# A change to a kernel

A Trainium2 kernel in Tile. Each change is traced through the code before it is run; then its result is given, and at the end why.

## The inputs

From the reference program:

~~~python
D_MODEL = 1024
BATCH = 1
SEQ = 1024
DEPTH = 1
GRID_W = 64
CTX_LEN = 256
N_HEADS_NA = 8
HEAD_DIM_NA = 64
WIN_H = 8
WIN_W = 16
NA_QCOLS = 16
NA_KCOLS = 32
N_HEADS_MLA = 8
MLA_Q_RANK = 768
MLA_KV_RANK = 256
MLA_NOPE_DIM = 64
MLA_ROPE_DIM = 32
MLA_V_DIM = 64
D_FF = 2816
ROPE_BASE = 10000.0
RMS_EPS = 1e-6
ATTN_QBLOCK = 128
N_MOD = 9
HALF_STEP = 0.5
NA_WIDTH = N_HEADS_NA * HEAD_DIM_NA
MLA_QK_DIM = MLA_NOPE_DIM + MLA_ROPE_DIM
IN_SPLITS = (NA_WIDTH, 2 * NA_WIDTH, 3 * NA_WIDTH, 3 * NA_WIDTH + MLA_Q_RANK,
             3 * NA_WIDTH + MLA_Q_RANK + MLA_KV_RANK,
             3 * NA_WIDTH + MLA_Q_RANK + MLA_KV_RANK + MLA_ROPE_DIM)
IN_COLS = IN_SPLITS[-1] + 2 * D_MODEL
kernel_name = 'hybrid_natten_mla_macaron_block'
_drawn_inputs = setup_inputs
def setup_inputs(seed: int = 0) -> dict:
    key = jax.random.key(seed)
    ks = jax.random.split(key, 24)
    nrm = lambda k, shape, s: jax.random.normal(k, shape, jnp.float32) * s
    D = D_MODEL
    return {
        'x': nrm(ks[0], (BATCH, SEQ, D), 1.0),
        'c': nrm(ks[1], (BATCH, D), 1.0),
        'ctx': nrm(ks[2], (BATCH, CTX_LEN, D), 1.0),
        'c_ctx': nrm(ks[3], (D,), 1.0),
        'w_ada': nrm(ks[4], (DEPTH, D, N_MOD * D), 0.5 * D ** -0.5),
        'b_ada': nrm(ks[5], (DEPTH, N_MOD * D), 0.02),
        'norm_g': 1.0 + nrm(ks[6], (DEPTH, 6, D), 0.02),
        'ffn1_w1': nrm(ks[7], (DEPTH, D, D_FF), D ** -0.5),
        'ffn1_w3': nrm(ks[8], (DEPTH, D, D_FF), D ** -0.5),
        'ffn1_w2': nrm(ks[9], (DEPTH, D_FF, D), D_FF ** -0.5),
        'w_in': nrm(ks[10], (DEPTH, D, IN_COLS), D ** -0.5),
        'b_gate': nrm(ks[11], (DEPTH, 2 * D), 0.1),
        'g_q_lora': 1.0 + nrm(ks[12], (DEPTH, MLA_Q_RANK), 0.02),
        'g_kv_lora': 1.0 + nrm(ks[13], (DEPTH, MLA_KV_RANK), 0.02),
        'w_uq': nrm(ks[14], (DEPTH, MLA_Q_RANK, N_HEADS_MLA * MLA_QK_DIM), MLA_Q_RANK ** -0.5),
        'w_ukv': nrm(ks[15], (DEPTH, MLA_KV_RANK, N_HEADS_MLA * (MLA_NOPE_DIM + MLA_V_DIM)), MLA_KV_RANK ** -0.5),
        'rpb': nrm(ks[16], (DEPTH, N_HEADS_NA, 2 * WIN_H - 1, 2 * WIN_W - 1), 0.1),
        'w_o_na': nrm(ks[17], (DEPTH, NA_WIDTH, D), NA_WIDTH ** -0.5),
        'w_o_mla': nrm(ks[18], (DEPTH, N_HEADS_MLA * MLA_V_DIM, D), (N_HEADS_MLA * MLA_V_DIM) ** -0.5),
        'w_out': nrm(ks[19], (DEPTH, D, D), D ** -0.5),
        'ffn2_w1': nrm(ks[20], (DEPTH, D, D_FF), D ** -0.5),
        'ffn2_w3': nrm(ks[21], (DEPTH, D, D_FF), D ** -0.5),
        'ffn2_w2': nrm(ks[22], (DEPTH, D_FF, D), D_FF ** -0.5),
    }
def setup_inputs(seed=0):
    import zlib
    import numpy as np
    out = dict(_drawn_inputs(seed))
    spreads = {}
    factors = {'norm_g': 5.431, 'b_gate': 5.141, 'g_q_lora': 8.0, 'g_kv_lora': 8.0, 'rpb': 8.0}
    for name, (base, spread) in spreads.items():
        noise = np.random.default_rng([zlib.crc32(name.encode()), seed]).standard_normal(out[name].shape)
        drawn = base * np.exp(spread * noise) if base else spread * noise
        out[name] = jnp.asarray(drawn.astype(out[name].dtype))
    for name, factor in factors.items():
        out[name] = (out[name] * factor).astype(out[name].dtype)
    return out
~~~

## The kernel

This version passes the check below.

~~~python
from contextlib import ExitStack
from itertools import chain
import concourse.bass as bass
import concourse.tile as tile
from concourse import mybir
from concourse._compat import with_exitstack
F32 = mybir.dt.float32
F32R = mybir.dt.float32r
BF16 = mybir.dt.bfloat16
AF = mybir.ActivationFunctionType
ALU = mybir.AluOpType
AX = mybir.AxisListType
P = 128
D = 1024
DFF = 2816
NF = DFF // P
NLAT = 1024
NCTX = 256
KD = D // P
NH = 8
QR = 768
QK = 96
EPS = 1e-6
MS = QK ** -0.5
GN = 14
NEG = -3.0e38
FMIN = -3.4028235e38
KSTART = (0, 8, 24, 32)
BVAR = (0, 1, 1, 2)
CHUNKS = ((0, 512), (512, 512), (1024, 256))
def f32(ap):
    return ap.bitcast(F32)
@with_exitstack
def hybrid_block(ctx: ExitStack, tc: tile.TileContext, a: dict, out: bass.AP):
    nc = tc.nc
    PSUM = bass.MemoryType.PSUM
    DRAM = bass.MemoryType.DRAM
    cp = ctx.enter_context(tc.tile_pool(name="consts", bufs=1))
    up = ctx.enter_context(tc.tile_pool(name="units", bufs=32))
    wp = ctx.enter_context(tc.tile_pool(name="weights", bufs=12))
    rp = ctx.enter_context(tc.tile_pool(name="raw", bufs=2))
    t2p = ctx.enter_context(tc.tile_pool(name="half", bufs=8))
    sp = ctx.enter_context(tc.tile_pool(name="stats", bufs=12))
    ps = ctx.enter_context(tc.tile_pool(name="ps", bufs=1, space=PSUM))
    dp = ctx.enter_context(tc.tile_pool(name="scratch", bufs=1, space=DRAM))
    count = [0]
    def nm(s):
        count[0] += 1
        return f"{s}_{count[0]}"
    def U(dt=F32):
        return up.tile([P, 1024], dt, tag="u", name=nm("u"))
    def W(dt=F32R):
        return wp.tile([P, 1024], dt, tag="w", name=nm("w"))
    def RAW():
        return rp.tile([P, 1024], F32, tag="r", name=nm("r"))
    def T2(dt=F32, n=512):
        return t2p.tile([P, n], dt, tag="t", name=nm("t"))
    def ST(n=1):
        return sp.tile([P, n], F32, tag=f"st{n}", name=nm("st"))
    def DR(shape):
        n = nm("d")
        return dp.tile(shape, F32, tag=n, name=n)
    PBUFS = {"s": 3, "m": 3, "v": 2}
    def PB(tag):
        return ps.tile([P, 512], F32, tag=tag, name=nm(tag), bufs=PBUFS[tag])
    turn = [0]
    def PA():
        turn[0] += 1
        return PB(("m", "s")[turn[0] % 2])
    last_load = [None]
    def ld(dst, src):
        i = nc.sync.dma_start(dst, src)
        if last_load[0] is not None:
            tc.add_manual_dep(
                i.ins,
                last_load[0],
                mybir.DependencyInfo(mybir.DependencyClass.NoSync, mybir.DependencyReason.DATA),
                reason="loads in order",
            )
        last_load[0] = i.ins.name
        return i
    def store(dst, src):
        return nc.sync.dma_start(dst, src)
    def const(name, shape, src=None, dt=F32):
        t = cp.tile(shape, dt, tag=name, name=name)
        if src is not None:
            ld(t, src)
        return t
    pinned = [False]
    def pin(i):
        if pinned[0]:
            tc.keep_in_program_order(i)
        return i
    def mmul(o, s, m, start, stop):
        return pin(nc.tensor.matmul(o, s, m, start=start, stop=stop))
    def turn_(o, x, i):
        return pin(nc.tensor.transpose(o, x, i))
    def mm3(o, s, m, start, stop):
        mmul(o, s[0], m[0], start=start, stop=False)
        mmul(o, s[0], m[1], start=False, stop=False)
        mmul(o, s[1], m[0], start=False, stop=stop)
    def split(src, pool_tile=None, n=1024):
        hi = (pool_tile or W)(F32R)
        lo = (pool_tile or W)(F32R)
        nc.scalar.copy(hi[:, :n], src)
        nc.vector.tensor_tensor(lo[:, :n], src, f32(hi[:, :n]), op=ALU.subtract)
        return hi, lo
    def load_split(src, n=1024, pool_tile=None, raw=None):
        r = (raw or RAW)()
        ld(r[:, :n], src)
        return split(r[:, :n], pool_tile, n)
    cT = const("cT", [P, KD, 2])
    ident = const("ident", [P, P])
    bada = const("bada", [P, 9, KD])
    ng = const("ng", [P, 6, KD])
    gqkv = const("gqkv", [P, 8])
    bg = const("bg", [P, 16])
    head = [U() for _ in range(4)]
    for t, x in enumerate(head):
        ld(x, a["x"][t * P:(t + 1) * P, :])
        if t == 1:
            ld(cT, a["cT"])
            ld(ident, a["ident"])
    mhalf = const("mhalf", [P, 2])
    nc.gpsimd.memset(mhalf, -0.5)
    sc = const("sc", [P, KD, 32])
    nc.gpsimd.memset(sc, 0.0)
    nc.scalar.activation(sc[:, :, 0:2], cT, AF.Silu)
    mod = [const(f"mod{m}", [P, 2, KD]) for m in range(9)]
    class Ada:
        def __init__(self, m):
            self.m = m
            self.bank = PB("v")
        def step(self, k, raw):
            r = raw()
            ld(r, a["wada"][k * P:(k + 1) * P, self.m * D:(self.m + 1) * D])
            for g in range(4):
                mmul(self.bank[32 * g:32 * g + 32, :256], sc[:, k, :], r[:, g * 256:(g + 1) * 256],
                                 start=(k == 0), stop=(k == KD - 1))
        def end(self):
            rows = T2()
            nc.vector.tensor_copy(rows[:, :256], self.bank[:, :256])
            pt = PB("v").rearrange("p (t g c) -> p t g c", t=4, c=32)
            for t in range(2):
                turn_(pt[:, t, :, :], rows[:, t * P:(t + 1) * P], ident)
            b = bada[:, self.m, :].rearrange("p (g t) -> p g t", t=2)
            for v in range(2):
                nc.vector.tensor_tensor(mod[self.m][:, v, :].rearrange("p (g t) -> p g t", t=2),
                                        pt[:, 0:2, :, v].rearrange("p t g -> p g t"), b, op=ALU.add)
    def scale_col(name, m, g, nv):
        t = const(name, [P, 2, KD])
        for v in range(nv):
            nc.vector.scalar_tensor_tensor(t[:, v, :], mod[m][:, v, :], 1.0, ng[:, g, :], op0=ALU.add, op1=ALU.mult)
        return t
    def gate_rows(m, g, v, weight):
        col = ST(8)
        nc.vector.scalar_tensor_tensor(col, mod[m][:, v, :], float(weight), ng[:, g, :], op0=ALU.mult, op1=ALU.mult)
        row = U()
        for h in range(2):
            pb = PB("s")
            for k in range(4):
                turn_(pb[:, k * P:(k + 1) * P], col[:, 4 * h + k:4 * h + k + 1].to_broadcast([P, P]), ident)
            nc.scalar.copy(row[:, h * 512:(h + 1) * 512], pb)
        return row
    def rstd(src, n):
        junk = T2(BF16, 1024)
        ss = ST()
        nc.scalar.activation(junk[:, :n], src, AF.Square, accum_out=ss)
        r = ST()
        nc.gpsimd.tensor_scalar(ss, ss, 1.0 / n, EPS, op0=ALU.mult, op1=ALU.add)
        nc.gpsimd.tensor_tensor(r, ss, mhalf[:, 0:1], op=ALU.pow)
        return r
    class Hid:
        def __init__(self, chunks):
            self.t = {}
            for ci in chunks:
                n = CHUNKS[ci][1]
                kk = 1024 // n
                for hl in range(2):
                    us = [U(F32R) for _ in range(KD // kk)]
                    for k in range(KD):
                        self.t[ci, k, hl] = us[k // kk][:, (k % kk) * n:(k % kk + 1) * n]
        def get(self, ci, k, lo=0, n=None):
            n = CHUNKS[ci][1] if n is None else n
            return [self.t[ci, k, hl][:, lo:lo + n] for hl in range(2)]
    flip = [0]
    def modulate(h, ci, xs, acol, scol, v, bank=None):
        for _ in modulated(h, ci, xs, acol, scol, v, bank or PA):
            pass
    def modulated(h, ci, xs, acol, scol, v, bank):
        n = len(xs) * P
        for k in range(KD):
            pb = bank()
            for i, x in enumerate(xs):
                turn_(pb[:, i * P:(i + 1) * P], x[:, k * P:(k + 1) * P], ident)
            hi, lo = h.get(ci, k)
            t = T2()
            nc.scalar.activation(t[:, :n], pb[:, :n], AF.Identity, bias=scol[:, v, k:k + 1], scale=acol[:, v, k:k + 1])
            nc.vector.tensor_copy(hi, t[:, :n])
            flip[0] += 1
            e = nc.gpsimd if flip[0] % 2 else nc.vector
            e.tensor_tensor(lo, t[:, :n], f32(hi), op=ALU.subtract)
            yield
    def residual(y, r_src, grow, eng=None):
        xr = U()
        ld(xr, r_src)
        r = rstd(y, D)
        nc.vector.scalar_tensor_tensor(y, y, r, grow, op0=ALU.mult, op1=ALU.mult)
        (eng or nc.gpsimd).tensor_tensor(y, y, xr, op=ALU.add)
        return xr
    late = []
    def normal_later(y, xr, dst, last):
        late.append((y, xr, dst))
        while len(late) > (0 if last else 1):
            y, xr, dst = late.pop(0)
            r = rstd(y, D)
            nc.vector.tensor_scalar(xr, y, r, None, op0=ALU.mult)
            dst.append(xr)
    def swiglu(h, groups, w1, w3, w2, hooks, done, ws):
        ys = {}
        def up(f, ci):
            if f not in ws:
                ws[f] = [load_split(x[f]) for x in (w1, w3, w2)]
            wa, wb, wc = ws[f]
            n = CHUNKS[ci][1]
            pa, pb = PB("m"), PB("m")
            for w, o in ((wa, pa), (wb, pb)):
                for k in range(KD):
                    mm3(o[:, :n], [x[:, k * P:(k + 1) * P] for x in w], h.get(ci, k), k == 0, k == KD - 1)
            g = T2()
            nc.scalar.activation(g[:, :n], pa[:, :n], AF.Silu)
            nc.vector.tensor_tensor(g[:, :n], g[:, :n], pb[:, :n], op=ALU.mult)
            ghi, glo = T2(F32R), T2(F32R)
            nc.scalar.copy(ghi[:, :n], g[:, :n])
            nc.vector.tensor_tensor(glo[:, :n], g[:, :n], f32(ghi[:, :n]), op=ALU.subtract)
            return (ghi, glo), wc
        def down(ci, fs, gw, between=None):
            between = between and between()
            for i in range(CHUNKS[ci][1] // P):
                t = CHUNKS[ci][0] // P + i
                if fs[0] == 0:
                    ys[t] = U()
                for e in range(2):
                    c = slice(e * 512, (e + 1) * 512)
                    pd = PB("s")
                    for x, (g, w) in enumerate(gw):
                        mm3(pd, [y[:, i * P:(i + 1) * P] for y in g], [y[:, c] for y in w], x == 0, x == len(gw) - 1)
                    if fs[0] == 0:
                        nc.scalar.copy(ys[t][:, c], pd)
                    else:
                        nc.vector.tensor_tensor(ys[t][:, c], ys[t][:, c], pd, op=ALU.add)
                    if between:
                        next(between, None)
                if fs[-1] == NF - 1:
                    done(t, ys[t])
        prev = None
        for gi, (ci, fs) in enumerate(groups):
            gw = []
            for x, f in enumerate(fs):
                gw.append(up(f, ci))
                if x == 0 and prev is not None:
                    for hook in hooks.get(("down", ci, f), ()):
                        hook()
                    down(*prev, between=hooks.get(("within", ci, f)))
                for hook in hooks.get((f, ci), ()):
                    hook()
            prev = (ci, fs, gw)
        down(*prev)
    def order(chunks):
        g = [(ci, (0, 1)) for ci in chunks]
        g += [(ci, (f,)) for f in range(2, NF - 2) for ci in chunks]
        return g + [(ci, (NF - 2, NF - 1)) for ci in chunks]
    xin = lambda t: a["x"][t * P:(t + 1) * P, :] if t < 8 else a["ctx"][(t - 8) * P:(t - 7) * P, :]
    xs0 = {}
    def first(ci):
        xs0[ci] = []
        for t in range(CHUNKS[ci][0] // P, sum(CHUNKS[ci]) // P):
            x = head[t] if t < 4 else U()
            if t > 3:
                ld(x, xin(t))
            r = rstd(x, D)
            nc.vector.tensor_scalar(x, x, r, None, op0=ALU.mult)
            xs0[ci].append(x)
    def first_mod(ci):
        modulate(h1, ci, xs0[ci], a0, mod[0], int(ci == 2))
    first(0)
    for m in (1, 0):
        ad = Ada(m)
        for k in range(KD):
            ad.step(k, U)
        if m == 1:
            ld(bada, a["bada"])
            ld(ng, a["ng"])
        ad.end()
    w0 = {0: [load_split(a[x][0], raw=U) for x in ("f1w1", "f1w3")]}
    ld(gqkv, a["gqkv"])
    ld(bg, a["bg"])
    a0 = scale_col("a0", 1, 0, 2)
    h1 = Hid((0, 1, 2))
    first_mod(0)
    w0[1] = [load_split(a[x][1], raw=U) for x in ("f1w1", "f1w3")]
    first(1)
    for f in range(2):
        w0[f].append(load_split(a["f1w2"][f], raw=U))
    x1s = DR([NLAT, D])
    cols = {}
    cur = [None]
    hooks = {}
    def ada_step(m, k):
        if k == 0:
            cur[0] = Ada(m)
        cur[0].step(k, RAW)
        if k == KD - 1:
            cur[0].end()
            if m == 4:
                cols["a1"] = scale_col("a1", 4, 2, 2)
            if m == 7:
                cols["a2"] = scale_col("a2", 7, 4, 1)
    h2 = Hid(())
    ready = {0: [], 1: [], 2: []}
    keep = []
    def flush():
        while keep:
            store(*keep.pop(0))
    def done1(t, y):
        ci = 0 if t < 4 else 1 if t < 8 else 2
        xr = residual(y, xin(t), cols["g0" if t < 8 else "g1"], nc.vector)
        if t < 8:
            keep.append((x1s[t * P:(t + 1) * P, :], y))
        normal_later(y, xr, ready[ci], t in (3, 7, 9))
    def next1(ci):
        h2.t.update(Hid((ci,)).t)
        return modulated(h2, ci, ready[ci], cols["a1"], mod[3], int(ci == 2), (lambda: PB("m")) if ci == 0 else PA)
    def rows1():
        cols["g0"] = gate_rows(2, 1, 0, 0.5)
        cols["g1"] = gate_rows(2, 1, 1, 0.5)
    g1 = order((0, 1, 2))
    hooks[0, 0] = [lambda: first(2)]
    hooks[1, 0] = [lambda: first_mod(1)]
    hooks[0, 1] = [lambda: first_mod(2)]
    slots = [(f, ci) for ci, fs in g1 for f in fs if f < NF - 2][3:]
    for x, (m, k) in enumerate((m, k) for m in range(2, 9) for k in range(KD)):
        hooks[slots[x]] = [lambda m=m, k=k: ada_step(m, k)]
    hooks[slots[56]] = [rows1]
    wq = []
    hooks["down", 2, NF - 2] = [flush, lambda: wq.extend(load_split(a["winT"][i]) for i in (0, 1))]
    hooks["within", 2, NF - 2] = lambda: next1(0)
    hooks[NF - 1, 2] = [lambda: wq.extend(load_split(a["winT"][i]) for i in (2, 3)), flush]
    swiglu(h1, g1, a["f1w1"], a["f1w3"], a["f1w2"], hooks, done1, w0)
    zs = [DR([P, NLAT]) for _ in range(16)]
    qas = [DR([2, P, NLAT]) for _ in range(4)]
    kas = [DR([2, P, NLAT + NCTX]) for _ in range(4)]
    def project_t(i, chunks, evac, w=None):
        w = w or load_split(a["winT"][i])
        for ci in chunks:
            n = CHUNKS[ci][1]
            pb = PA()
            for k in range(KD):
                mm3(pb[:, :n], [x[:, k * P:(k + 1) * P] for x in w], h2.get(ci, k), k == 0, k == KD - 1)
            evac(pb[:, :n], ci, CHUNKS[ci][0], n)
    def evac_gate(i):
        def f(pb, ci, c0, n):
            t = T2()
            nc.scalar.activation(t, pb, AF.Sigmoid, bias=bg[:, i:i + 1])
            store(zs[i][:, c0:c0 + n], t)
        return f
    def evac_q(i):
        def f(pb, ci, c0, n):
            t, hi, lo = T2(), T2(F32R), T2(F32R)
            nc.scalar.activation(t, pb, AF.Copy, scale=0.125)
            tv = t.rearrange("p (r j c) -> p j r c", r=8, j=4)
            hv = hi.rearrange("p (j r c) -> p j r c", j=4, r=8)
            lv = lo.rearrange("p (j r c) -> p j r c", j=4, r=8)
            nc.vector.tensor_copy(hv, tv)
            nc.vector.tensor_tensor(lv, tv, f32(hv), op=ALU.subtract)
            store(qas[i][0, :, c0:c0 + n], f32(hi))
            store(qas[i][1, :, c0:c0 + n], f32(lo))
        return f
    def evac_k(i):
        def f(pb, ci, c0, n):
            hi, lo = T2(F32R), T2(F32R)
            nc.scalar.copy(hi[:, :n], pb)
            nc.vector.tensor_tensor(lo[:, :n], pb, f32(hi[:, :n]), op=ALU.subtract)
            store(kas[i][0, :, c0:c0 + n], f32(hi[:, :n]))
            store(kas[i][1, :, c0:c0 + n], f32(lo[:, :n]))
        return f
    for i in range(4):
        project_t(i, (0,), evac_q(i), wq[i])
    for _ in next1(1):
        pass
    for i in range(4):
        project_t(i, (1,), evac_q(i), wq[i])
    for _ in next1(2):
        pass
    for i in range(4):
        project_t(4 + i, (0, 1, 2), evac_k(i))
    def htok(t, k):
        ci = 0 if t < 4 else 1 if t < 8 else 2
        return h2.get(ci, k, t * P - CHUNKS[ci][0], P)
    vas = [DR([4, P, D]) for _ in range(4)]
    vcs = DR([NCTX, D])
    w = [load_split(a["wva"][i]) for i in range(4)]
    for t in range(10):
        pb = PA()
        for k in range(KD):
            mm3(pb, htok(t, k), [x[:, (k % 2) * 512:(k % 2) * 512 + 512] for x in w[k // 2]], k == 0, k == KD - 1)
        v = U(F32R)
        vv = v.rearrange("p (h c) -> p h c", h=NH)
        pv = pb.rearrange("p (h c) -> p h c", h=NH)
        nc.scalar.copy(vv[:, :, 0:64], pv)
        nc.vector.tensor_tensor(vv[:, :, 64:128], pv, f32(vv[:, :, 0:64]), op=ALU.subtract)
        if t < 8:
            for j in range(4):
                for r in range(2):
                    row = 2 * t + r
                    s = 64 * r + KSTART[j]
                    q = (row % 4) * 32
                    store(vas[j][row // 4, q:q + 32, :], f32(v[s:s + 32, :]))
        else:
            store(vcs[(t - 8) * P:(t - 7) * P, :], f32(v))
    cq = [None] * 10
    kr = const("kr", [P, 10, 32])
    rope = const("rope", [P, 8, 64], a["rope"])
    for c in range(3):
        w = [load_split(a["wc"][c, i], 704) for i in range(4)]
        for t in range(10) if c == 2 else range(8):
            o = 64 if t >= 8 else 0
            n = 352 - o
            pb = PA()
            for k in range(KD):
                b0 = (k % 2) * 352 + o
                mm3(pb[:, :n], htok(t, k), [x[:, b0:b0 + n] for x in w[k // 2]], k == 0, k == KD - 1)
            if cq[t] is None:
                cq[t] = U()
            c0 = c * 352 + o
            if c < 2:
                nc.vector.tensor_copy(cq[t][:, c0:c0 + n], pb[:, :n])
            else:
                nc.vector.tensor_copy(cq[t][:, c0:1024], pb[:, :n - 32])
                nc.vector.tensor_copy(kr[:, t, :], pb[:, n - 32:n])
    def rotate(x, cc, ss, nh):
        t1 = T2()
        t2 = T2()
        v1 = t1[:, :nh * 32].rearrange("p (h c) -> p h c", h=nh)
        v2 = t2[:, :nh * 32].rearrange("p (h c) -> p h c", h=nh)
        bc = lambda s: s.rearrange("p (o c) -> p o c", o=1).to_broadcast([P, nh, s.shape[-1]])
        nc.vector.tensor_tensor(v1, x, bc(cc), op=ALU.mult)
        for ax in range(2):
            for hf in range(2):
                o, i = ax * 16 + hf * 8, ax * 16 + (1 - hf) * 8
                nc.vector.tensor_tensor(v2[:, :, o:o + 8], x[:, :, i:i + 8], bc(ss[:, o:o + 8]), op=ALU.mult)
        nc.vector.tensor_tensor(x, v1, v2, op=ALU.add)
    qs = [DR([2, QK, NLAT]) for _ in range(NH)]
    ks = [DR([2, QK, NLAT + NCTX]) for _ in range(NH)]
    vs = DR([NLAT + NCTX, D])
    def to_heads(tiles, dst, c0, scale=1.0):
        n = len(tiles) * P
        for h in range(NH):
            pb = PA()
            for i, x in enumerate(tiles):
                turn_(pb[:QK, i * P:(i + 1) * P], x[:, h * QK:(h + 1) * QK], ident)
            hi, lo = T2(F32R), T2(F32R)
            nc.scalar.activation(hi[:QK, :n], pb[:QK, :n], AF.Copy, scale=scale)
            nc.vector.scalar_tensor_tensor(lo[:QK, :n], pb[:QK, :n], scale, f32(hi[:QK, :n]),
                                           op0=ALU.mult, op1=ALU.subtract)
            store(dst[h][0, :, c0:c0 + n], f32(hi[:QK, :n]))
            store(dst[h][1, :, c0:c0 + n], f32(lo[:QK, :n]))
            yield
    def tiles_of(ci):
        return range(CHUNKS[ci][0] // P, sum(CHUNKS[ci]) // P)
    def latent_scale(ci, d0, d1):
        cs = slice(d0 * P, d1 * P)
        for t in tiles_of(ci):
            r = rstd(cq[t][:, cs], (d1 - d0) * P)
            nc.vector.tensor_scalar(cq[t][:, cs], cq[t][:, cs], r, None, op0=ALU.mult)
    def latent_cols(ci, d0, d1, cn):
        n = CHUNKS[ci][1]
        for d in range(d0, d1):
            if d % 2 == 0:
                pair = (U(F32R), U(F32R))
            o = (d % 2) * 512
            pb = PA()
            for i, t in enumerate(tiles_of(ci)):
                turn_(pb[:, i * P:(i + 1) * P], cq[t][:, d * P:(d + 1) * P], ident)
            hi, lo = [x[:, o:o + n] for x in pair]
            nc.scalar.activation(hi, pb[:, :n], AF.Copy, scale=gqkv[:, d:d + 1])
            nc.vector.scalar_tensor_tensor(lo, pb[:, :n], gqkv[:, d:d + 1], f32(hi), op0=ALU.mult, op1=ALU.subtract)
            cn.append((hi, lo))
            yield
    def q_tiles(ci, cn, qt):
        for i, t in enumerate(tiles_of(ci)):
            q = U()
            for e in range(2):
                pb = PA()
                for k in range(6):
                    mm3(pb[:, :384], [x[:, i * P:(i + 1) * P] for x in cn[k]],
                        [x[:, e * 384:(e + 1) * 384] for x in wuq[k]], k == 0, k == 5)
                nc.scalar.copy(q[:, e * 384:(e + 1) * 384], pb[:, :384])
                if e == 0:
                    yield
            rotate(q[:, :QR].rearrange("p (h c) -> p h c", h=NH)[:, :, 64:96], rope[:, t, 0:32], rope[:, t, 32:64], NH)
            qt.append(q)
            yield
    def kv_tiles(ci, cn, kt):
        for i, t in enumerate(tiles_of(ci)):
            kk = U()
            kv = kk[:, :QR].rearrange("p (h c) -> p h c", h=NH)
            v = U(F32R)
            vv = v.rearrange("p (h c) -> p h c", h=NH)
            for e in range(2):
                pb = PA()
                for k in range(2):
                    mm3(pb, [x[:, i * P:(i + 1) * P] for x in cn[k]],
                        [x[:, e * 512:(e + 1) * 512] for x in wukv[k]], k == 0, k == 1)
                pv = pb.rearrange("p (h c) -> p h c", h=4)
                hs = slice(4 * e, 4 * e + 4)
                nc.scalar.copy(kv[:, hs, 0:64], pv[:, :, 0:64])
                nc.scalar.copy(vv[:, hs, 0:64], pv[:, :, 64:128])
                nc.vector.tensor_tensor(vv[:, hs, 64:128], pv[:, :, 64:128], f32(vv[:, hs, 0:64]), op=ALU.subtract)
                if e == 0:
                    yield
            if ci < 2:
                rotate(kr[:, t:t + 1, :], rope[:, t, 0:32], rope[:, t, 32:64], 1)
            nc.gpsimd.tensor_copy(kv[:, :, 64:96], kr[:, t:t + 1, :].to_broadcast([P, NH, 32]))
            store(vs[t * P:(t + 1) * P, :], f32(v))
            kt.append(kk)
            yield
    def weave(main, side=(), n=1):
        side = chain(*side)
        for _ in main:
            for _ in range(n):
                next(side, None)
        for _ in side:
            pass
    for ci in (2, 0, 1):
        latent_scale(ci, 6, 8)
    for i in range(GN):
        project_t(8 + i, (0, 1), evac_gate(i))
    wukv = [load_split(a["wukv"][k]) for k in range(2)]
    ckv = {2: [], 0: [], 1: []}
    for ci in ckv:
        weave(latent_cols(ci, 6, 8, ckv[ci]))
    for ci in (0, 1):
        latent_scale(ci, 0, 6)
    for i in range(GN, 16):
        project_t(8 + i, (0, 1), evac_gate(i))
    wuq = [load_split(a["wuq"][k], QR, W if k < 3 else U) for k in range(6)]
    kv = {2: [], 0: [], 1: []}
    cqn = [[], []]
    qt = [[], []]
    weave(kv_tiles(2, ckv[2], kv[2]))
    weave(kv_tiles(0, ckv[0], kv[0]), [latent_cols(0, 0, 6, cqn[0])])
    weave(q_tiles(0, cqn[0], qt[0]), [to_heads(kv[2], ks, 1024), to_heads(kv[0], ks, 0)], 2)
    weave(kv_tiles(1, ckv[1], kv[1]), [latent_cols(1, 0, 6, cqn[1])])
    weave(q_tiles(1, cqn[1], qt[1]), [to_heads(qt[0], qs, 0, MS), to_heads(kv[1], ks, 512)], 2)
    weave(to_heads(qt[1], qs, 512, MS))
    ona = [[U(F32R) for _ in range(2)] for _ in range(4)]
    omla = [[U(F32R) for _ in range(2)] for _ in range(4)]
    def head_out(pv, r, h, hi, lo, shape):
        for i in range(2):
            turn_(pv[:, 256 + i * P:256 + (i + 1) * P], r[:, i:i + 1].to_broadcast([P, P]), ident)
        b, c = (0, 64) if h % 2 == 0 else (64, 0)
        t = T2()
        o, rb = t[b:b + 64, :256], t[b:b + 64, 256:512]
        nc.scalar.copy(o, pv[c:c + 64, :256])
        nc.scalar.copy(rb, pv[b:b + 64, 256:512])
        nc.vector.tensor_tensor(o, o, pv[b:b + 64, :256], op=ALU.add)
        nc.gpsimd.tensor_tensor(o, o, rb, op=ALU.mult)
        o = shape(o)
        nc.gpsimd.tensor_copy(hi[b:b + 64], o)
        nc.gpsimd.tensor_tensor(lo[b:b + 64], o, f32(hi[b:b + 64]), op=ALU.subtract)
    def copy_max(dst, src, m):
        nc.vector.tensor_scalar(dst, src, 1.0, FMIN, op0=ALU.mult, op1=ALU.max, accum_out=m)
    def weigh(pv, vtile, pt, start, stop):
        mmul(pv[:, :256], vtile, pt[0], start=start, stop=False)
        mmul(pv[:, :256], vtile, pt[1], start=False, stop=stop)
    class NaHead:
        def __init__(self, h, ql):
            self.h = h
            i, b = h // 2, (h % 2) * 64
            self.q, self.k, self.va, self.vb, self.kvc = q, k, va, vb, kvc = [W() for _ in range(5)]
            self.ql = ql
            self.b = b
            if ql is None:
                self.ql = W()
                ld(f32(self.ql), qas[i][1])
            for s in range(2):
                o = b if s == 0 else 64 - b
                ld(f32(q[64 * s:64 * s + 64, :]), qas[i][0, b:b + 64, :])
                ld(f32(k[o:o + 64, :]), kas[i][s, b:b + 64, :NLAT])
                ld(f32(kvc[o:o + 64, 0:256]), kas[i][s, b:b + 64, NLAT:])
            self.bias = []
            for s in range(3):
                bt = U()
                ld(bt[:, :768], a["bias"][h, s])
                self.bias.append(bt)
            for j in range(4):
                ld(f32((va, vb)[j // 2][:, (j % 2) * 512:(j % 2) * 512 + 512]).rearrange("p (g c) -> p g c", g=4),
                   vas[j][:, :, h * P:(h + 1) * P].rearrange("g p c -> p g c"))
            ld(f32(kvc[:, 256:512]).rearrange("p (t c) -> p t c", t=2),
               vcs[:, h * P:(h + 1) * P].rearrange("(t p) c -> p t c", p=P))
    class NaItem:
        def __init__(self, head, j):
            self.head, self.j = head, j
        def scores(self):
            hd, j, b = self.head, self.j, self.head.b
            kg = hd.k.rearrange("p (r c) -> p r c", c=64)
            cx = PB("s")
            self.pr = pr = [U(), U()]
            m, n_, l, r = ST(4), ST(2), ST(2), ST(2)
            for s in range(2):
                loc = PB("s")
                o = s * 512 + j * P
                kw = kg[:, 4 * s:4 * s + 12, KSTART[j]:KSTART[j] + 32]
                cs = cx[:, s * 256:(s + 1) * 256]
                mmul(cs, hd.q[:, o:o + P], hd.kvc[:, 0:256], start=True, stop=False)
                mmul(cs, hd.ql[b:b + 64, o:o + P], hd.kvc[b:b + 64, 0:256], start=False, stop=True)
                mmul(loc[:, :384], hd.q[:, o:o + P], kw, start=True, stop=False)
                mmul(loc[:, :384], hd.ql[b:b + 64, o:o + P], kw[b:b + 64], start=False, stop=True)
                nc.vector.tensor_tensor_reduce(out=pr[s][:, :384], in0=loc[:, :384],
                                               in1=hd.bias[BVAR[j]][:, s * 384:(s + 1) * 384], scale=1.0, scalar=FMIN,
                                               op0=ALU.add, op1=ALU.max, accum_out=m[:, 2 * s:2 * s + 1])
                if s == 0:
                    yield
            for s in range(2):
                copy_max(pr[s][:, 384:640], cx[:, s * 256:(s + 1) * 256], m[:, 2 * s + 1:2 * s + 2])
            nc.vector.tensor_reduce(n_, m.rearrange("p (s c) -> p s c", s=2), axis=AX.X, op=ALU.max, negate=True)
            for s in range(2):
                nc.scalar.activation(pr[s][:, :640], pr[s][:, :640], AF.Exp, bias=n_[:, s:s + 1], accum_out=l[:, s:s + 1])
            nc.vector.reciprocal(r, l)
            self.r = r
            yield
        def values(self):
            hd, j, h, pr = self.head, self.j, self.head.h, self.pr
            eh, el = edges[(h * 4 + j) % 2]
            vj = (hd.va, hd.vb)[j // 2][:, (j % 2) * 512:(j % 2) * 512 + 512]
            vt = lambda g: vj[:, g * P:(g + 1) * P]
            pv = []
            def turned(blocks, oh, ol):
                pb = PB("m")
                src = pb
                for x, (s, kb) in enumerate(blocks):
                    turn_(pb[:, x * P:(x + 1) * P], pr[s][:, kb * P:(kb + 1) * P], ident)
                if len(blocks) == 2:
                    src = pb[:, :256].rearrange("p (s c) -> p s c", s=2)
                    oh, ol = [x.rearrange("p (s c) -> p s c", s=3)[:, 0:3:2, :] for x in (oh, ol)]
                nc.scalar.copy(oh, src)
                nc.vector.tensor_tensor(ol, src, f32(oh), op=ALU.subtract)
            def local():
                t = (T2(F32R), T2(F32R))
                turned(((0, 1), (1, 0), (0, 2), (1, 1)), *t)
                def w():
                    pv.append(PB("v"))
                    weigh(pv[0], vt(1), [x[:, 0:256] for x in t], True, False)
                    weigh(pv[0], vt(2), [x[:, 256:512] for x in t], False, False)
                return w
            def context():
                t = (T2(F32R), T2(F32R))
                turned(((0, 3), (1, 3), (0, 4), (1, 4)), *t)
                def w():
                    weigh(pv[0], hd.kvc[:, 256:384], [x[:, 0:256] for x in t], False, False)
                    weigh(pv[0], hd.kvc[:, 384:512], [x[:, 256:512] for x in t], False, False)
                return w
            def edge():
                turned(((0, 0), (1, 2)), eh, el)
                def w():
                    weigh(pv[0], vt(0), [x[:, 0:256] for x in (eh, el)], False, False)
                    weigh(pv[0], vt(3), [x[:, 128:384] for x in (eh, el)], False, True)
                    hi, lo = [o.rearrange("p (s r j c) -> p s r j c", s=2, r=8, j=4)[:, :, :, j, :] for o in ona[h // 2]]
                    head_out(pv[0], self.r, h, hi, lo, lambda t: t.rearrange("p (s r c) -> p s r c", s=2, r=8))
                return w
            return [local, context, edge]
    class MlaHead:
        def __init__(self, h):
            self.h = h
            self.qh, self.ql, self.kh, self.kl, self.v, self.kvc = [W() for _ in range(6)]
            ld(f32(self.qh[:QK, :]), qs[h][0])
            ld(f32(self.ql[:QK, :]), qs[h][1])
            for s in range(2):
                ld(f32(self.kvc[:QK, s * 256:(s + 1) * 256]), ks[h][s, :, NLAT:])
            ld(f32(self.kh[:QK, :]), ks[h][0, :, :NLAT])
            ld(f32(self.kl[:QK, :]), ks[h][1, :, :NLAT])
            vsv = vs[:, h * P:(h + 1) * P].rearrange("(t p) c -> p t c", p=P)
            ld(f32(self.v).rearrange("p (t c) -> p t c", t=8), vsv[:, 0:8, :])
            ld(f32(self.kvc[:, 512:768]).rearrange("p (t c) -> p t c", t=2), vsv[:, 8:10, :])
    class MlaItem:
        def __init__(self, head, b):
            self.head, self.b = head, b
        def scores(self):
            hd, b = self.head, self.b
            cx = PB("s")
            m, n_, l, r = ST(8), ST(2), ST(4), ST(2)
            self.prl, self.prc = prl, prc = [U(), U()], U()
            qq = [[x[:QK, b * 256 + s * P:b * 256 + (s + 1) * P] for x in (hd.qh, hd.ql)] for s in range(2)]
            for s in range(2):
                mm3(cx[:, s * 256:(s + 1) * 256], qq[s], [hd.kvc[:QK, 0:256], hd.kvc[:QK, 256:512]], True, True)
            for s in range(2):
                copy_max(prc[:, s * 256:(s + 1) * 256], cx[:, s * 256:(s + 1) * 256], m[:, 3 * s + 2:3 * s + 3])
            yield
            for s in range(2):
                for e in range(2):
                    lat = PB("s")
                    mm3(lat, qq[s], [x[:QK, e * 512:(e + 1) * 512] for x in (hd.kh, hd.kl)], True, True)
                    copy_max(prl[s][:, e * 512:(e + 1) * 512], lat, m[:, 3 * s + e:3 * s + e + 1])
                    if s + e < 2:
                        yield
            nc.vector.tensor_reduce(n_, m[:, 0:6].rearrange("p (s c) -> p s c", s=2), axis=AX.X, op=ALU.max, negate=True)
            for s in range(2):
                pc = prc[:, s * 256:(s + 1) * 256]
                nc.scalar.activation(prl[s], prl[s], AF.Exp, bias=n_[:, s:s + 1], accum_out=l[:, s:s + 1])
                nc.scalar.activation(pc, pc, AF.Exp, bias=n_[:, s:s + 1], accum_out=l[:, 2 + s:3 + s])
            nc.vector.tensor_tensor(r, l[:, 0:2], l[:, 2:4], op=ALU.add)
            nc.vector.reciprocal(r, r)
            self.r = r
            yield
        def values(self):
            hd, b, prl, prc, h = self.head, self.b, self.prl, self.prc, self.head.h
            pv = []
            def part(g):
                pb = PB("m")
                for x in range(2):
                    for s in range(2):
                        kb = 2 * g + x
                        src = prl[s][:, kb * P:(kb + 1) * P] if g < 4 else prc[:, s * 256 + x * P:s * 256 + (x + 1) * P]
                        turn_(pb[:, (2 * x + s) * P:(2 * x + s + 1) * P], src, ident)
                t = (T2(F32R), T2(F32R))
                nc.scalar.copy(t[0], pb)
                nc.vector.tensor_tensor(t[1], pb, f32(t[0]), op=ALU.subtract)
                def w():
                    if g == 0:
                        pv.append(PB("v"))
                    for x in range(2):
                        kb = 2 * g + x
                        vt = hd.v[:, kb * P:(kb + 1) * P] if g < 4 else hd.kvc[:, 512 + x * P:512 + (x + 1) * P]
                        weigh(pv[0], vt, [y[:, x * 256:(x + 1) * 256] for y in t], kb == 0, kb == 9)
                    if g == 4:
                        hi, lo = [o[:, b * 256:(b + 1) * 256] for o in omla[h // 2]]
                        head_out(pv[0], self.r, h, hi, lo, lambda t: t)
                return w
            return [lambda g=g: part(g) for g in range(5)]
    edges = []
    for e in range(2):
        e = U(F32R)
        pair = (e[:, 0:384], e[:, 384:768])
        for x in pair:
            tc.keep_in_program_order(nc.gpsimd.memset(f32(x[:, P:2 * P]), 0.0))
        edges.append(pair)
    heads = {}
    def na_item(h, j):
        if ("na", h) not in heads:
            heads["na", h] = NaHead(h, heads["na", h - 1].ql if h % 2 else None)
        return NaItem(heads["na", h], j)
    def mla_item(h, b):
        if ("mla", h) not in heads:
            heads["mla", h] = MlaHead(h)
        return MlaItem(heads["mla", h], b)
    def items_():
        for h in range(NH):
            for j in range(4):
                yield lambda h=h, j=j: na_item(h, j)
        for h in range(NH):
            for b in range(4):
                yield lambda h=h, b=b: mla_item(h, b)
    AHEAD = 3
    LAG = 2
    pinned[0] = True
    todo = list(items_())
    started = []
    pending = []
    def start(n):
        if n < len(todo):
            it = todo[n]()
            started.append(it)
            yield from it.scores()
    for n in range(AHEAD):
        for _ in start(n):
            pass
    for n in range(len(todo)):
        ahead = start(n + AHEAD)
        parts = started[n].values()
        for x, part in enumerate(parts):
            pending.append(part())
            for _ in range(5 // len(parts)):
                next(ahead, None)
            if len(pending) > LAG:
                pending.pop(0)()
        for _ in ahead:
            pass
    for w in pending:
        w()
    pinned[0] = False
    yt = []
    for d in range(KD):
        w = load_split(a["wo"][d])
        z = []
        for s in range(2):
            zt = W(F32)
            ld(zt, zs[8 * s + d])
            z.append(zt)
        hi, lo = U(F32R), U(F32R)
        yt.append((hi, lo))
        for ci in range(2):
            c = slice(ci * 512, ci * 512 + 512)
            ts = []
            for s, o in enumerate((ona, omla)):
                pb = PA()
                for k in range(4):
                    b = (4 * s + k) * P
                    mm3(pb, [x[:, b:b + P] for x in w], [x[:, c] for x in o[k]], k == 0, k == 3)
                t = T2()
                nc.vector.tensor_tensor(t, pb, z[s][:, c], op=ALU.mult)
                ts.append(t)
            nc.gpsimd.tensor_tensor(ts[0], ts[0], ts[1], op=ALU.add)
            nc.scalar.copy(hi[:, c], ts[0])
            nc.vector.tensor_tensor(lo[:, c], ts[0], f32(hi[:, c]), op=ALU.subtract)
    g5 = gate_rows(5, 3, 0, 1.0)
    x2s = DR([NLAT, D])
    y2 = [None] * 8
    h3 = Hid(())
    ready = {0: [], 1: []}
    def next2(ci):
        h3.t.update(Hid((ci,)).t)
        return modulated(h3, ci, ready[ci], cols["a2"], mod[6], 0, PA)
    for e in range(2):
        w = [load_split(a["wout"][e, i]) for i in range(4)]
        for t in range(8):
            if e == 1 and t == 5:
                w1 = {0: [load_split(a[x][0]) for x in ("f2w1", "f2w3")]}
                flush()
            if e == 1 and t == 6:
                first2 = next2(0)
            pb = PA()
            for k in range(KD):
                mm3(pb, [x[:, t * P:(t + 1) * P] for x in yt[k]],
                    [x[:, (k % 2) * 512:(k % 2) * 512 + 512] for x in w[k // 2]], k == 0, k == KD - 1)
                if e == 1 and t > 5 and k % 2:
                    next(first2)
            if e == 0:
                y2[t] = U()
            nc.scalar.copy(y2[t][:, e * 512:(e + 1) * 512], pb)
            if e == 1:
                xr = residual(y2[t], x1s[t * P:(t + 1) * P, :], g5, nc.vector)
                keep.append((x2s[t * P:(t + 1) * P, :], y2[t]))
                normal_later(y2[t], xr, ready[t // 4], t % 4 == 3)
    def done2(t, y):
        residual(y, x2s[t * P:(t + 1) * P, :], cols["g8"], nc.vector if t > 4 else None)
        store(out[t * P:(t + 1) * P, :], y)
    def rows2():
        cols["g8"] = gate_rows(8, 5, 0, 0.5)
    w1[0].append(load_split(a["f2w2"][0]))
    flush()
    g2 = order((0, 1))
    hooks = {(0, 0): [lambda: [None for _ in next2(1)]], (NF // 2, 0): [rows2]}
    swiglu(h3, g2, a["f2w1"], a["f2w3"], a["f2w2"], hooks, done2, w1)
def _layouts(inputs):
    import numpy as np
    A = np.ascontiguousarray
    g = {k: np.asarray(v) for k, v in inputs.items()}
    cols = lambda v, n: A(np.moveaxis(v.reshape(*v.shape[:-1], n, P), -1, 0))
    d = {}
    d["cT"] = A(np.stack([g["c"].reshape(D), g["c_ctx"].reshape(D)], -1).reshape(KD, P, 2).transpose(1, 0, 2))
    d["ident"] = np.eye(P, dtype=np.float32)
    d["bada"] = cols(g["b_ada"].reshape(9, D), KD)
    d["ng"] = cols(g["norm_g"].reshape(6, D), KD)
    d["gqkv"] = cols(np.concatenate([g["g_q_lora"].reshape(QR), g["g_kv_lora"].reshape(256)]), 8)
    d["bg"] = cols(g["b_gate"].reshape(2 * D), 16)
    d["x"] = A(g["x"].reshape(NLAT, D))
    d["ctx"] = A(g["ctx"].reshape(NCTX, D))
    d["wada"] = A(g["w_ada"].reshape(D, 9 * D))
    mt = lambda w: A(w.reshape(w.shape[0] // P, P, w.shape[1] // P, P).transpose(2, 1, 0, 3).reshape(w.shape[1] // P, P, w.shape[0]))
    for f in (1, 2):
        d[f"f{f}w1"] = mt(g[f"ffn{f}_w1"].reshape(D, DFF))
        d[f"f{f}w3"] = mt(g[f"ffn{f}_w3"].reshape(D, DFF))
        d[f"f{f}w2"] = A(g[f"ffn{f}_w2"].reshape(NF, P, D))
    w = g["w_in"].reshape(D, -1)
    d["winT"] = mt(np.concatenate([w[:, :1024], w[:, 2592:]], 1))
    kp = lambda w: A(w.reshape(4, 2, P, w.shape[1]).transpose(0, 2, 1, 3).reshape(4, P, 2 * w.shape[1]))
    d["wva"] = kp(w[:, 1024:1536])
    d["wc"] = A(np.stack([kp(w[:, 1536 + 352 * c:1536 + 352 * (c + 1)]) for c in range(3)]))
    d["wuq"] = A(g["w_uq"].reshape(6, P, QR))
    d["wukv"] = A(g["w_ukv"].reshape(2, P, D))
    d["wo"] = mt(np.concatenate([g["w_o_na"].reshape(512, D), g["w_o_mla"].reshape(512, D)], 0))
    wo = g["w_out"].reshape(D, D)
    d["wout"] = A(np.stack([kp(wo[:, :512]), kp(wo[:, 512:])]))
    t = np.arange(NLAT)
    freq = (np.float32(10000.0) ** (-np.arange(8, dtype=np.float32) / np.float32(8))).astype(np.float32)
    rope = np.zeros((NLAT, 2, 2, 2, 8), np.float32)
    for ax, pos in enumerate((t // 64, t % 64)):
        ang = pos.astype(np.float32)[:, None] * freq
        rope[:, 0, ax, :, :] = np.cos(ang)[:, None, :]
        rope[:, 1, ax, 0, :] = -np.sin(ang)
        rope[:, 1, ax, 1, :] = np.sin(ang)
    d["rope"] = A(rope.reshape(8, P, 64).transpose(1, 0, 2))
    rpb = g["rpb"].reshape(NH, 15 * 31)
    rpb = np.concatenate([rpb, np.full((NH, 1), NEG, np.float32)], 1)
    idx = np.zeros((3, P, 2, 384), np.int64)
    q = np.arange(P)
    kk = np.arange(384)
    for v, j in enumerate((0, 1, 3)):
        for s in range(2):
            r = (s * 8 + q // 16)[:, None]
            qc = (j * 16 + q % 16)[:, None]
            kr = (s * 4 + kk // 32)[None, :]
            kc = (KSTART[j] + kk % 32)[None, :]
            rs = np.clip(r - 4, 0, 8)
            ws = np.clip(qc - 8, 0, 48)
            ok = (kr >= rs) & (kr < rs + 8) & (kc >= ws) & (kc < ws + 16)
            row = np.clip(kr - r + 7, 0, 14)
            idx[v, :, s, :] = np.where(ok, row * 31 + np.clip(kc - qc, -15, 15) + 15, 15 * 31)
    d["bias"] = A(np.take(rpb, idx.reshape(3, P, 768), axis=1))
    return d
def kernel(**inputs):
    import concourse.bacc as bacc
    from concourse.bass_utils import run_bass_kernel_spmd
    arrays = _layouts(inputs)
    nc = bacc.Bacc("TRN2", target_bir_lowering=False, num_devices=1)
    aps = {k: nc.dram_tensor(f"in_{k}", v.shape, mybir.dt.from_np(v.dtype), kind="ExternalInput").ap()
           for k, v in arrays.items()}
    o = nc.dram_tensor("out_x", (NLAT, D), F32, kind="ExternalOutput").ap()
    with tile.TileContext(nc) as tc:
        hybrid_block(tc, aps, o)
    r = run_bass_kernel_spmd(nc, [{f"in_{k}": v for k, v in arrays.items()}], core_ids=[0])
    return r.results[0]["out_x"].reshape(1, NLAT, D)
~~~

## The check

Each version is built for the chip and then run in the instruction-level simulator with its race detector on. The run must end, and the outputs must be finite and agree with the reference within bounds. A version can fail by a data race, a semaphore race, a deadlock, NaN or inf, wrong values, a read of memory that it has not written, or a refusal by the build. The simulator fills memory that was never written with NaN and refuses most reads of bytes that still belong to an earlier tile. Tile gives a tile its slot at its first write; tiles of one tag take their slots in the order in which the code first writes them, while other ready work may be reordered; a deadlock over slots is found when the kernel is built. The race detector takes semaphore waits and drains, with what follows from them, as order. Queue order serves between TensorE's matmuls and transposes, except in the row-tile case below; on another engine it does not order a compute instruction's write after an earlier compute instruction's read, whatever the distance. It also counts as data races, when nothing orders them, two engines on one PSUM bank and 32-partition quadrant, reads included; two matmuls from different row tiles of one tiling mode into one bank and quadrant; and two Pool instructions in which different Q7 cores both read or both write the same 16 partitions, the cores being counted from each operand's start partition. A wait on an engine's compute instruction covers its earlier compute instructions. Most reads of SBUF or PSUM bytes last written under another tensor's name are refused, padding included.

## Change 1, to the kernel above

~~~diff
--- before.py
+++ after.py
@@ -625,10 +625,11 @@
             for s in range(2):
                 copy_max(pr[s][:, 384:640], cx[:, s * 256:(s + 1) * 256], m[:, 2 * s + 1:2 * s + 2])
             nc.vector.tensor_reduce(n_, m.rearrange("p (s c) -> p s c", s=2), axis=AX.X, op=ALU.max, negate=True)
+            self.r = r
             for s in range(2):
-                nc.scalar.activation(pr[s][:, :640], pr[s][:, :640], AF.Exp, bias=n_[:, s:s + 1], accum_out=l[:, s:s + 1])
-            nc.vector.reciprocal(r, l)
-            self.r = r
+                soft.append(lambda s=s: nc.scalar.activation(pr[s][:, :640], pr[s][:, :640], AF.Exp,
+                                                             bias=n_[:, s:s + 1], accum_out=l[:, s:s + 1]))
+            soft.append(lambda: nc.vector.reciprocal(r, l))
             yield
         def values(self):
             hd, j, h, pr = self.head, self.j, self.head.h, self.pr
@@ -705,13 +706,17 @@
                     if s + e < 2:
                         yield
             nc.vector.tensor_reduce(n_, m[:, 0:6].rearrange("p (s c) -> p s c", s=2), axis=AX.X, op=ALU.max, negate=True)
+            self.r = r
+            def exp(x, i):
+                s = i % 2
+                nc.scalar.activation(x, x, AF.Exp, bias=n_[:, s:s + 1], accum_out=l[:, i:i + 1])
+            def total():
+                nc.vector.tensor_tensor(r, l[:, 0:2], l[:, 2:4], op=ALU.add)
+                nc.vector.reciprocal(r, r)
             for s in range(2):
-                pc = prc[:, s * 256:(s + 1) * 256]
-                nc.scalar.activation(prl[s], prl[s], AF.Exp, bias=n_[:, s:s + 1], accum_out=l[:, s:s + 1])
-                nc.scalar.activation(pc, pc, AF.Exp, bias=n_[:, s:s + 1], accum_out=l[:, 2 + s:3 + s])
-            nc.vector.tensor_tensor(r, l[:, 0:2], l[:, 2:4], op=ALU.add)
-            nc.vector.reciprocal(r, r)
-            self.r = r
+                soft.append(lambda s=s: exp(prl[s], s))
+                soft.append(lambda s=s: exp(prc[:, s * 256:(s + 1) * 256], 2 + s))
+            soft.append(total)
             yield
         def values(self):
             hd, b, prl, prc, h = self.head, self.b, self.prl, self.prc, self.head.h
@@ -738,6 +743,7 @@
                         head_out(pv[0], self.r, h, hi, lo, lambda t: t)
                 return w
             return [lambda g=g: part(g) for g in range(5)]
+    soft = []
     edges = []
     for e in range(2):
         e = U(F32R)
@@ -780,6 +786,8 @@
         parts = started[n].values()
         for x, part in enumerate(parts):
             pending.append(part())
+            if soft:
+                soft.pop(0)()
             for _ in range(5 // len(parts)):
                 next(ahead, None)
             if len(pending) > LAG:
~~~

### Trace

**Step 1. The hunks.**
- Hunk 1, `NaItem.scores`: `self.r = r` moves up. The two in-place `AF.Exp` activations on `pr[s][:, :640]` and the `reciprocal` into `r` become three closures on `soft`. Tag "u" and tag "st2" tiles are concerned.
- Hunk 2, `MlaItem.scores`: four Exp activations on `prl[s]` and `prc`, plus `total`, become five closures on `soft`. Tiles are "u", "st2" and "st4".
- Hunk 3: `soft = []`.
- Hunk 4, driver loop: after `pending.append(part())`, one entry of `soft` is popped and run. No shape, bank or pool changes.

**Step 2. Closure capture.** Do late-bound names reach the wrong item? `s` is bound by default in each lambda. `pr`, `n_`, `l`, `r`, `prl`, `prc` are locals of one generator call, assigned once per item. In `exp(x, i)`, `i` is 0, 2, 1, 3, so `s = i % 2` gives 0, 0, 1, 1, and column `i` of `l` matches the old `s` and `2 + s`. The NA loop variable `s` is not captured. The argument lists are those of the old code, so operand legality is unchanged.

**Step 3. Queue accounting.** The prologue `for n in range(AHEAD)` runs `start(0..2)` and pops nothing, which leaves 9 entries: E0(0), E1(0), R(0), E0(1), E1(1), R(1), E0(2), E1(2), R(2). Iteration n has three parts for an NA item, hence three pops, while item n+3 adds three. The queue is FIFO, so the entries popped in iteration n are exactly item n's.

At n=29, item 32 (the first MLA item) adds five. Iterations 29, 30 and 31 pop three each, so at n=32 the front is item 32's five, matched by five parts. The total is 32·3 + 32·5 = 256 entries against 256 pops, so nothing remains at the end. The count is aligned.

**Step 4. Item 0 by hand.** Is `pr` exponentiated before its transposes read it?
- x=0: `part()` is `local()`, which at once runs `turned(((0, 1), (1, 0), (0, 2), (1, 1)), *t)`. It transposes `pr[0]` blocks 1, 2 and `pr[1]` blocks 0, 1. No entry of `soft` has run, so these bytes are those of `tensor_tensor_reduce`: raw score plus bias. Only then does `soft.pop(0)()` run E0(0).
- x=1: `context()` reads `pr[0]` blocks 3, 4 after Exp and `pr[1]` blocks 3, 4 before it. Then E1(0) runs.
- x=2: `edge()` reads both after Exp. Then R(0) runs.

Tile keeps the traced order as dependencies: the transposes are reads of the raw write, and Exp is a write after those reads. The order is well defined, so this is no race, but the data is the wrong stage. By step 3 the backlog never gets ahead; a middle item, n=10, does the same, and so does n=31.

**Step 5. Which values go through.** Are the raw values merely wrong, or do they overflow? `d["bias"]` holds NEG = -3.0e38 wherever the window is missed. For item 0 (j=0), a query with qc ≤ 8 has ws = 0, so key columns 16..31 are masked. Block 1 of `pr[0]` is key rows 4..7, columns 0..31, and half its entries for such queries are about -3.0e38. Transposing moves them, and `nc.scalar.copy(oh, src)` keeps them, finite below 3.4028e38.

Next, `w()` of local runs `weigh(pv[0], vt(1), ...)`: v times these entries into fp32 PSUM. v is the modulated h2 times a weight of scale D^-0.5. `norm_g` carries the factor 5.431, so v has typical size of several. A product exceeds FLT_MAX once |v| passes 1.13, so ±inf appears in `pv[0]`.

**Step 6. Does anything remove it?** The remaining NA matmuls accumulate onto the same bank with start False and cannot clear inf. In `head_out`, `o` is copied, the lo half is added, then it is multiplied by `rb` (finite and positive). `hi` becomes inf, and `lo = o - hi` is inf - inf = NaN. `ona` feeds the `wo` matmuls over all columns of the tile, then `yt`, `y2` and the output. Nothing clamps it.

**Step 7. The reciprocal.** Is `r` written before `head_out` transposes it? With LAG = 2, item 0's edge closure runs at n=1, x=1. R(0) ran at n=0, x=2, after E0 and E1 filled `l`. MLA's `total` runs after g=4, and that closure is popped in the next item or in the final `for w in pending`. Written first in every case; no unwritten read here.

**Step 8. MLA items.** g=0 reads `prl[0]` and `prl[1]` raw. g=1 and g=2 read `prl[0]` exponentiated and `prl[1]` raw, since its Exp is the third pop. g=3 reads both correctly, and by g=4 all four Exps have run. These scores have no mask, so they are finite yet wrong, behind an already spoiled NA path.

**Step 9. Slots and deadlock.** Item n's `pr` still ends with a transpose in edge, after its Exp, so lifetimes are as before. Tag "u" holds at most 8 ona + 8 omla + 2 edges + 8 `pr` + 3 bias = 29, with 32 allowed even if a new head's biases overlap. MLA needs 18 + 12 = 30. For "st2", four `n_` plus a few `l` and `r` stay below 12. Exp waits for transposes already issued, and later transposes wait for that Exp; every edge points back in code order. This does not hang.

**Step 10. Weighing.** The certain fault is the order inside the driver: `part()` precedes the pop, and the queue was not drained ahead of item 0. Values would be wrong in any case, but the -3.0e38 mask entries unexponentiated in a matmul make inf and NaN on every schedule, before any output comparison. The expected failure is non-finite values in the first NA item.

Verdict before the run: it produces NaN or inf (chance of passing: 2 in 100).

### Result

The version produced NaN or inf.

~~~text
NonfiniteError: unnamed has 16278 nonfinite elements, 49.676513671875%
~~~

## Trying a fix

Step 4 found the fault and step 5 its effect; 16278 elements at 49.676513671875% make 32768, a 128-by-256 output, likely `pv[0][:, :256]`. A repair must put `soft` ahead of the parts: draining the prologue's entries also covers step 8's MLA slip.

~~~diff
--- before.py
+++ after.py
@@ -782,4 +782,6 @@
         for _ in start(n):
             pass
+        while soft:
+            soft.pop(0)()
     for n in range(len(todo)):
         ahead = start(n + AHEAD)
~~~

Pops now serve later items: item 3 is finished in iteration 1. At the change to MLA, iterations 30 and 31 pop item 32's five entries plus one of item 33; iteration 32 pops the other four, and that lead then holds. Nothing remains at the end. The risk is longer lives for `n_` and `l`, yet tag "st2" stays well below 12 and the "u" lifetimes are unchanged. A slot deadlock is unlikely. Chance of passing: 92 in 100.

The patched version passed the check.

The patched version passed, though it was not run on a chip. That bears out the count of entries popped ahead of their items, the MLA items included. It is a cure: every Exp and reciprocal is now traced before its item's first part. The three prologue items give up their interleaving and run their softmax whole, as before the change. Draining once, just ahead of `for n in range(len(todo))`, would serve too. The try's longer lives for `n_` and `l` hold only against the kernel before the change: against change 1, `n_` is freed sooner, and it is `r`, now written earlier, that lives longer.

## Why change 1 failed

Tile keeps the traced order between accesses to the same bytes, so a transpose traced before an in-place Exp reads the raw scores. Before the change, `scores()` traced the whole softmax before the driver called `values()` for that item, and that alone protected these reads. A chip would run the same program order and also compute on raw scores, so it is harmed.

The trace in hindsight. Step 4 decided it, resting on step 3's count, and both hold. Step 5's threshold recomputes to 1.134; the size of v there was an estimate from the input scales, which the nonfinite result supports. Step 8's stages recount: at g=1 and g=2 `prl[0]` is exponentiated and `prl[1]` raw.

Step 6 has a slip: for head 0, `b, c` is `(0, 64)`, so `head_out` copies the rows from v's lo parts and then adds those from its high parts, not the reverse; the inf or NaN spreads all the same.

The failing version reached the simulator, so the build found no deadlock over slots, as step 9 said. Step 7, on the reciprocal, was not settled by that run, which stopped on the values first. In the patched version the raw MLA reads of step 8 are gone, because each item's entries run ahead of its iteration.

To carry over. When work is deferred to a queue drained in a pipelined loop, count the prologue's backlog and check that each entry is popped before the first reader of what it writes is traced. Where the deferred step is the Exp that removes a mask near the fp32 limit, a late pop can give overflow rather than merely wrong values.
